# A change to a kernel

A Trainium2 kernel in Tile. Each change is traced through the code before it is run; then its result is given, and at the end why.

## The inputs

From the reference program:

~~~python
D_MODEL = 2048
BATCH = 1
SEQ = 256
DEPTH = 1
N_META = 16
HEAD_DIM = 128
FOX_HEADS = 8
SB_HEADS = 8
FOX_WIDTH = FOX_HEADS * HEAD_DIM
SB_WIDTH = SB_HEADS * HEAD_DIM
D_FF = 5632
Q_BLOCK = 128
RMS_EPS = 1e-6
FFN_RESIDUAL_WEIGHT = 0.5
FORGET_BIAS_INIT = 3.0
IN_SIZES = [FOX_WIDTH, FOX_WIDTH, FOX_WIDTH, FOX_HEADS,
            SB_WIDTH, SB_WIDTH, SB_WIDTH,
            D_MODEL, D_MODEL]
IN_PROJ_WIDTH = sum(IN_SIZES)
IN_SPLIT_POINTS = [int(v) for v in np.cumsum(IN_SIZES)[:-1]]
kernel_name = "hybrid_fox_stickbreak_macaron"
_drawn_inputs = setup_inputs
def setup_inputs(seed: int = 0) -> dict:
    key = jax.random.key(seed)
    ks = jax.random.split(key, 20)
    f32 = jnp.float32
    nrm = lambda k, shape, fan_in: jax.random.normal(k, shape, f32) * (fan_in ** -0.5)
    gain = lambda k, shape: 1.0 + 0.02 * jax.random.normal(k, shape, f32)
    return {
        "x": jax.random.normal(ks[0], (BATCH, SEQ, D_MODEL), f32),
        "meta_tokens": jax.random.normal(ks[1], (N_META, D_MODEL), f32),
        "ffn1_norm": gain(ks[2], (DEPTH, D_MODEL)),
        "ffn1_w_gate": nrm(ks[3], (DEPTH, D_MODEL, D_FF), D_MODEL),
        "ffn1_w_up": nrm(ks[4], (DEPTH, D_MODEL, D_FF), D_MODEL),
        "ffn1_w_down": nrm(ks[5], (DEPTH, D_FF, D_MODEL), D_FF),
        "mix_norm": gain(ks[6], (DEPTH, D_MODEL)),
        "w_in": nrm(ks[7], (DEPTH, D_MODEL, IN_PROJ_WIDTH), D_MODEL),
        "b_forget": FORGET_BIAS_INIT + 0.1 * jax.random.normal(ks[8], (DEPTH, FOX_HEADS), f32),
        "fox_q_norm": gain(ks[9], (DEPTH, FOX_HEADS, HEAD_DIM)),
        "fox_k_norm": gain(ks[10], (DEPTH, FOX_HEADS, HEAD_DIM)),
        "w_branch_fox": nrm(ks[11], (DEPTH, FOX_WIDTH, D_MODEL), FOX_WIDTH),
        "w_branch_sb": nrm(ks[12], (DEPTH, SB_WIDTH, D_MODEL), SB_WIDTH),
        "w_out": nrm(ks[13], (DEPTH, D_MODEL, D_MODEL), D_MODEL),
        "ffn2_norm": gain(ks[14], (DEPTH, D_MODEL)),
        "ffn2_w_gate": nrm(ks[15], (DEPTH, D_MODEL, D_FF), D_MODEL),
        "ffn2_w_up": nrm(ks[16], (DEPTH, D_MODEL, D_FF), D_MODEL),
        "ffn2_w_down": nrm(ks[17], (DEPTH, D_FF, D_MODEL), D_FF),
    }
def setup_inputs(seed=0):
    import zlib
    import numpy as np
    out = dict(_drawn_inputs(seed))
    spreads = {}
    factors = {'ffn1_norm': 6.221,
     'mix_norm': 5.869,
     'b_forget': 19.374,
     'fox_q_norm': 8.0,
     'fox_k_norm': 8.0,
     'ffn2_norm': 7.493}
    for name, (base, spread) in spreads.items():
        noise = np.random.default_rng([zlib.crc32(name.encode()), seed]).standard_normal(out[name].shape)
        drawn = base * np.exp(spread * noise) if base else spread * noise
        out[name] = __import__('jax').numpy.asarray(drawn.astype(out[name].dtype))
    for name, factor in factors.items():
        out[name] = (out[name] * factor).astype(out[name].dtype)
    return out
~~~

## The kernel

This version passes the check below. Parts that the changes do not touch are left out, as marked.

~~~python
from contextlib import ExitStack
import concourse.bass as bass
import concourse.tile as tile
from concourse import mybir
from concourse._compat import with_exitstack
from concourse.masks import make_identity
F32 = mybir.dt.float32
F32R = mybir.dt.float32r
AF = mybir.ActivationFunctionType
ALU = mybir.AluOpType
AX = mybir.AxisListType
PSUM = bass.MemoryType.PSUM
DRAM = bass.MemoryType.DRAM
P = 128
D = 2048
KT = D // P
DFF = 5632
FT = DFF // P
NR = 256
NM = 16
NT = NR + NM
HD = 128
EPS = 1e-6
NEG = -(2.0 ** 100)
SCALE = HD ** -0.5
LN_EXP = "natural_log_exp_and_others"
V_BUFS = 24
SLOT = 1152
RAW_BUFS = 5
SPLIT_BUFS = 3
LOAD_AHEAD = 6
SECOND_AHEAD = 9
SUMS_PACE = 0.94
SUMS_FROM = 20
PRE_BUFS = 9
F_BUFS = 8
SPLIT_AHEAD = 2
class Block:
    def __init__(self, w, row0, kts, col0, cols, rhs, n, evac, by_token=False, before=None, stacked=0):
        self.stacked = stacked
        self.w, self.row0, self.kts, self.col0, self.cols = w, row0, kts, col0, cols
        self.rhs, self.n, self.evac, self.by_token, self.before = rhs, n, evac, by_token, before
@with_exitstack
def hybrid_layer(ctx: ExitStack, tc: tile.TileContext, x, meta_tokens, ffn1_norm, ffn1_w_gate, ffn1_w_up,
                 ffn1_w_down, mix_norm, w_in, b_forget, fox_q_norm, fox_k_norm, w_branch_fox, w_branch_sb,
                 w_out, ffn2_norm, ffn2_w_gate, ffn2_w_up, ffn2_w_down, out):
    nc = tc.nc
    act, dve, pe = nc.scalar, nc.vector, nc.tensor
    out = out[0]
    cp = ctx.enter_context(tc.tile_pool(name="const", bufs=1))
    phases = []
    def phase(title):
        if phases:
            phases.pop().release()
        if title:
            phases.append(tc.alloc_tile_pool(name=title, reuse_waits="tile"))
    vp = ctx.enter_context(tc.tile_pool(name="vals", bufs=V_BUFS))
    wp = ctx.enter_context(tc.tile_pool(name="weights", bufs=SPLIT_BUFS))
    tp = ctx.enter_context(tc.tile_pool(name="temps", bufs=1))
    psp = ctx.enter_context(tc.tile_pool(name="psum", bufs=8, space=PSUM))
    dp = ctx.enter_context(tc.tile_pool(name="scratch", bufs=1, space=DRAM))
    phase("sums")
    uid = [0]
    def name(tag):
        uid[0] += 1
        return f"{tag}_{uid[0]}"
    def slot(shape, dt):
        return vp.tile(shape, dt, tag="v", name=name("v"))
    class Wide:
        def __init__(self):
            t = slot([P, SLOT], F32R)
            a, b = (t[:, c:c + 2 * NT].rearrange("p (m t) -> p m t", m=2) for c in (32, SLOT - 2 * NT))
            self.of = ((a[:, 0, :], a[:, 1, :], a), (b[:, 1, :], b[:, 0, :], b))
    class Even:
        def __init__(self, n):
            t = slot([P, 2, 2, n], F32R)
            self.of = [(t[:, i, 0, :], t[:, i, 1, :], t[:, i, :, :]) for i in range(2)]
            self.tile = t
    def operand(n):
        return Wide() if n == NT else Even(n)
    def temp(shape, dt, tag, bufs=1):
        return tp.tile(shape, dt, tag=tag, name=name(tag), bufs=bufs)
    def ptile(shape, dt, tag, bufs=1):
        return phases[-1].tile(shape, dt, tag=tag, name=name(tag), bufs=bufs)
    def aux():
        return psp.tile([P, 512], F32, tag="ps", name=name("aux"))
    def const(shape, dt, tag):
        return cp.tile(shape, dt, tag=tag, name=tag)
    lanes = {k: [] for k in ("misc", "prep", "attend", "turn")}
    waits = dict.fromkeys(lanes, 0)
    def tick():
        for k, lane in lanes.items():
            if waits[k]:
                waits[k] -= 1
            while lane and not waits[k]:
                try:
                    waits[k] = next(lane[0]) or 1
                except StopIteration:
                    lane.pop(0)
    def drain(*which):
        while any(lanes[k] for k in which):
            tick()
    ident = const([P, P], F32, "ident")
    make_identity(nc, ident)
    ones = const([P, P], F32, "ones")
    nc.gpsimd.memset(ones[:], 1.0)
    eps_c = const([P, 1], F32, "eps")
    nc.gpsimd.memset(eps_c[:], EPS)
    grow = const([64, P], F32, "grow")
    grow1 = const([16, P], F32, "grow1")
    nc.scalar.dma_start(grow1[:], ffn1_norm.rearrange("o (k p) -> (o k) p", p=P))
    for i, g in enumerate((ffn1_norm, mix_norm, ffn2_norm)):
        nc.gpsimd.dma_start(grow[16 * i:16 * i + 16, :], g.rearrange("o (k p) -> (o k) p", p=P))
    nc.gpsimd.dma_start(grow[48:56, :], fox_q_norm[0])
    nc.gpsimd.dma_start(grow[56:64, :], fox_k_norm[0])
    bfg = const([8, 1], F32, "bfg")
    nc.gpsimd.dma_start(bfg[:], b_forget.rearrange("o h -> h o"))
    exps = []
    def tables():
        return tc.keep_in_program_order(act.preload_act_table_set(LN_EXP)).ins
    gcol1 = const([P, 16], F32, "gcol1")
    gcol = const([P, 64], F32, "gcol")
    gq = const([P, 8], F32, "gq")
    def other_constants():
        yield 8
        g_ps = aux()
        pe.transpose(g_ps[:, :64], grow[:], ident[:64, :64])
        dve.tensor_copy(gcol[:], g_ps[:, :64])
        dve.tensor_scalar(gq[:], gcol[:, 48:56], SCALE, None, op0=ALU.mult)
        yield
    ac = {}
    def open_attention():
        phase("attention")
        for n in ("onesr", "urev", "urevm", "negone"):
            ac[n] = ptile([P, P], F32R, n)
        ac["smask"] = ptile([P, 2, NR], F32, "smask")
        ac["pw"] = ptile([P, 2, 384], F32, "pw")
        nc.gpsimd.memset(ac["pw"][:, :, NT:], 0.0)
        lanes["misc"].append(attention_constants())
    def attention_constants():
        tc.keep_in_program_order(dve.tensor_copy(ac["onesr"][:], ones[:]))
        tc.keep_in_program_order(dve.tensor_scalar(ac["negone"][:], ones[:], -1.0, None, op0=ALU.mult))
        nc.gpsimd.memset(ac["smask"][:], 0.0)
        strictly_before(ac["smask"], NEG)
        yield 4
        t = ptile([P, 2, NT], F32, "F3")
        nc.gpsimd.memset(t[:, :, :P], 0.0)
        nc.gpsimd.memset(t[:, 0, :P], -1.0)
        nc.gpsimd.affine_select(t[:, 0, :P], t[:, 0, :P], pattern=[[-1, P]], compare_op=ALU.is_ge,
# ... lines 150 to 161 left out
    def strictly_before(t, fill):
        for i in range(2):
            nc.gpsimd.affine_select(t[:, i, :], t[:, i, :], pattern=[[1, NR]], compare_op=ALU.is_gt,
                                    fill=fill, base=-128 * i, channel_multiplier=-1)
    def split(hi, lo, src):
        act.activation(hi, src, AF.Copy)
        dve.tensor_tensor(lo, src, hi.bitcast(F32), op=ALU.subtract)
    def rsqrt_newton(dst, y, half):
        dve.tensor_tensor(dst, y, y, op=ALU.mult)
        dve.tensor_tensor(dst, dst, half, op=ALU.mult)
        dve.scalar_tensor_tensor(dst, dst, 1.5, y, op0=ALU.add, op1=ALU.mult)
    def split_stacked(hi, lo, src, n, p0):
        act.activation(hi, src, AF.Copy)
        dve.tensor_tensor(lo[:, :n], src[:, :n], hi[:, :n].bitcast(F32), op=ALU.subtract)
        stack(hi[:, n:], src[:, n:], p0)
    def stack(hi, src, p0):
        ps = slice(p0, p0 + 32)
        dve.tensor_tensor(hi[ps], src[ps], hi[ps].bitcast(F32), op=ALU.subtract)
    def copies_of_meta(t, c):
        nc.gpsimd.memset(t[:, c + NM:c + P], 0.0)
        to = t[:, c + 32:c + 96].rearrange("p (a b) -> p a b", a=2)[:, :, :NM]
        nc.gpsimd.tensor_copy(to, t[:, c:c + NM].unsqueeze(1).to_broadcast([P, 2, NM]))
    def pair(t, k):
        return t.of[k % 2][:2]
    class Norm:
        def __init__(self, g0, n, wide=True):
            self.g0, self.n, self.wide = g0, n, wide
            self.parts = []
            self.acc = temp([P, NT], F32, "sqacc")
            self.done, self.then, self.lag = False, None, 11
            self.r = temp([P, NT], F32, "rbc", bufs=2) if wide else None
            self.rtok = temp([P, 2], F32, "rtok", bufs=2)
        def tile_of(self, kt):
            if kt % 2 == 0:
                self.parts.append(operand(self.n))
            return pair(self.parts[kt // 2], kt)
        def add(self, kt, src):
# ... lines 199 to 206 left out
            else:
                s = temp([P, NT], F32, "sq", bufs=2)[:, :self.n]
                act.activation(s, src, AF.Square)
                dve.tensor_tensor(acc, acc, s, op=ALU.add)
# ... lines 211 to 213 left out
        def finish(self):
            if self.wide:
                self.by_feature()
                yield 2
            self.by_token()
            self.done = True
            yield 1
            if self.then:
                yield from self.then()
        def by_token(self):
            ps = aux()
            for i in range(2):
                pe.matmul(ps[:, i:i + 1], self.acc[:, i * P:(i + 1) * P], ones[:, :1], start=True, stop=True)
            half = temp([P, 4], F32, "st", bufs=4)
            y = temp([P, 4], F32, "st", bufs=4)
            dve.tensor_scalar(half[:, :2], ps[:, :2], -0.5 / D, -0.5 * EPS, op0=ALU.mult, op1=ALU.add)
            with tc.issue_after(tables()):
                act.activation(y[:, :2], ps[:, :2], AF.Ln, scale=1.0 / D, bias=eps_c[:])
            act.activation(y[:, :2], y[:, :2], AF.Exp, scale=-0.5)
            rsqrt_newton(self.rtok[:], y[:, :2], half[:, :2])
        def by_feature(self):
            n, ps = self.n, aux()
            pe.matmul(ps[:, :n], ones[:], self.acc[:, :n], start=True, stop=True)
            y = temp([P, NT], F32, "sq", bufs=2)[:, :n]
            half = temp([P, NT], F32, "half")[:, :n]
            with tc.issue_after(tables()):
                act.activation(y, ps[:, :n], AF.Ln, scale=1.0 / D, bias=eps_c[:])
            act.activation(y, y, AF.Exp, scale=-0.5)
            dve.tensor_scalar(half, ps[:, :n], -0.5 / D, -0.5 * EPS, op0=ALU.mult, op1=ALU.add)
            rsqrt_newton(self.r[:, :n], y, half)
        def rhs(self, kt):
            return self.parts[kt // 2].of[kt % 2]
    res = [slot([P, 4, NT], F32) for _ in range(4)]
    def resid(kt):
        return res[kt // 4][:, kt % 4, :]
# ... lines 249 to 257 left out
    def load_x(c):
        t = slot([P, 2, 256], F32)
        q = nc.sync.dma_start(t[:], x[0][:, c * 256:(c + 1) * 256].rearrange("(t p) d -> p t d", p=P))
        xs.append(t)
        return q
    def load_meta(h):
        return nc.sync.dma_start(ms[:, h, :],
                                 meta_tokens[:, h * 1024:(h + 1) * 1024].rearrange("t (k p) -> k t p", p=P))
    def warm_up(n):
        p = aux()
        for i in range(n):
            pe.matmul(p[:, :P], warm, warm, start=True, stop=True)
    def first_gains():
        g_ps = aux()
        pe.transpose(g_ps[:, :16], grow1[:], ident[:16, :16])
        dve.tensor_copy(gcol1[:], g_ps[:, :16])
    def first_meta(p, h):
        pe.transpose(p[:, h * P:(h + 1) * P], ms[:, h, :], ident[:])
        ks = slice(h * KT // 2, (h + 1) * KT // 2)
        t = p[:, :2 * P].rearrange("p (k t) -> p k t", t=NM)[:, ks, :]
        g = gcol1[:][:, ks].unsqueeze(2).to_broadcast([P, KT // 2, NM])
        dve.tensor_tensor(mgain[:, ks, :], t, g, op=ALU.mult)
    def first_transposes(c):
        ps = [aux(), aux()]
        for i in range(2):
            for j in range(2):
                pe.transpose(ps[i][:, j * P:(j + 1) * P], xs[c][:, j, i * P:(i + 1) * P], ident[:])
        return ps
    def first_parts(kt, p):
        hi, lo = norm1.tile_of(kt)
        g = gcol1[:, kt:kt + 1]
        act.activation(hi[:, :NR], p[:, :NR], AF.Copy, scale=g)
        dve.scalar_tensor_tensor(lo[:, :NR], p[:, :NR], g, hi[:, :NR].bitcast(F32), op0=ALU.mult, op1=ALU.subtract)
    def first_meta_parts(c):
        for kt in (2 * c, 2 * c + 1):
            src = mgain[:, kt, :]
            hi, lo = (a[:, NR:] for a in pair(norm1.parts[c], kt))
            act.activation(hi, src, AF.Copy)
            dve.tensor_tensor(lo, src, hi.bitcast(F32), op=ALU.subtract)
    def first_residual(c, ps):
        for i in range(2):
            dve.tensor_copy(resid(2 * c + i)[:, :NR], ps[i][:, :NR])
    def first_norm(c):
        ps = first_transposes(c)
        for i in range(2):
            first_parts(2 * c + i, ps[i])
        first_meta_parts(c)
        split_unit(c)
        first_residual(c, ps)
        for i in {1: (0, 1), 4: (4, 5), 5: (6,), 6: (7,), 7: ()}.get(c, (c,)):
            first_squares(i)
        if c == 2:
            meta_squares()
# ... lines 311 to 314 left out
        ps = first_transposes(0)
# ... lines 316 to 328 left out
    def first_squares(c):
        for j in range(2):
            s = temp([P, 256], F32, "sq", bufs=2)
            act.activation(s[:], xs[c][:, j, :], AF.Square, accum_out=sums[:, j, c:c + 1])
    def meta_squares():
        dve.tensor_reduce(msel, ident[:].rearrange("p (k t) -> p t k", t=NM), axis=AX.X, op=ALU.add)
        for h in range(2):
            s = temp([P, 256], F32, "sq", bufs=2)
            act.activation(s[:, :P], ms[:, h, :], AF.Square, accum_out=msum[:, h:h + 1])
    def first_factors():
        a = temp([P, 4], F32, "st", bufs=4)
        y = temp([P, 4], F32, "st", bufs=4)
        half = temp([P, 4], F32, "st", bufs=4)
        pm = aux()
        for h in range(2):
            pe.matmul(pm[:NM, :1], msel, msum[:, h:h + 1], start=h == 0, stop=h == 1)
        dve.memset(a[:], 1.0)
        dve.tensor_reduce(a[:, 0:2], sums[:, 0:2, :], axis=AX.X, op=ALU.add)
        dve.tensor_copy(a[:NM, 2:3], pm[:NM, :1])
        act.activation(y[:], a[:], AF.Ln, scale=1.0 / D, bias=eps_c[:])
        act.activation(y[:], y[:], AF.Exp, scale=-0.5)
        dve.tensor_scalar(half[:], a[:], -0.5 / D, -0.5 * EPS, op0=ALU.mult, op1=ALU.add)
        rsqrt_newton(a[:], y[:], half[:])
        diag = temp([P, NT], F32, "half")
        for j in range(2):
            dve.tensor_scalar(diag[:, j * P:(j + 1) * P], ident[:], a[:, j:j + 1], None, op0=ALU.mult)
        dve.tensor_scalar(diag[:NM, NR:NT], ident[:NM, :NM], a[:NM, 2:3], None, op0=ALU.mult)
        yield 11
        p = aux()
        pe.matmul(p[:, :NR], ones[:], diag[:, :NR], start=True, stop=True)
        pe.matmul(p[:, NR:NT], ones[:NM, :], diag[:NM, NR:NT], start=True, stop=True)
        dve.tensor_copy(norm1.r[:], p[:, :NT])
        norm1.done = True
        yield 2
    blocks = []
    def turn(u, dest, t0):
        yield 6
        for j0 in range(0, 4, 2):
            p = aux()
            for j in range(2):
                for i in range(2):
                    c = (j0 + j) * P
                    pe.transpose(p[:, (2 * j + i) * P:(2 * j + i + 1) * P], u[:, i, c:c + P], ident[:])
            h = operand(NR)
            split(h.tile[:, :, 0, :], h.tile[:, :, 1, :], p[:].rearrange("p (j t) -> p j t", j=2))
            dest[(t0 + j0) // 2] = h
            yield 2
    def ffn(norm_of, n, wg, wu, wd, parts, down):
        hs = {}
        def gate_up(part, tiles):
            for b0 in range(0, len(tiles), 4):
                sil = {}
                def begin(b0=b0, sil=sil):
                    sil["t"] = slot([P, 4, n], F32)
                def ev_gate(j, ps, sil=sil):
                    s = sil["t"][:, j, :]
                    assert norm_of().done
                    dve.tensor_tensor(s, ps[:, :n], norm_of().r[:, :n], op=ALU.mult)
                    act.activation(s, s, AF.Silu)
                def ev_up(j, ps, b0=b0, sil=sil, part=part):
                    if j % 2 == 0:
                        hs[part, b0 + j] = operand(n)
                    hi, lo = pair(hs[part, b0 + j // 2 * 2], j)
                    s = sil["t"][:, j, :]
                    u = temp([P, NT], F32, "sq", bufs=2)[:, :n]
                    dve.tensor_tensor(u, ps[:, :n], norm_of().r[:, :n], op=ALU.mult)
                    dve.tensor_tensor(u, u, s, op=ALU.mult)
                    split(hi, lo, u)
                rhs = lambda kt: norm_of().rhs(kt)
                col = tiles[b0] * P
                gate_begin = begin
                def ev_gate0(j, ps, begin=gate_begin, ev=ev_gate):
                    if j == 0:
                        begin()
                    ev(j, ps)
                blocks.append(Block(wg, 0, KT, col, 512, rhs, n, ev_gate0))
                blocks.append(Block(wu, 0, KT, col, 512, rhs, n, ev_up))
        t0 = 0
        for part, count in enumerate(parts):
            tiles = list(range(t0, t0 + count))
            gate_up(part, tiles)
            for c in range(4):
                def rhs(kt, part=part):
                    return hs[part, kt // 2 * 2].of[kt % 2]
                blocks.append(Block(wd, t0 * P, count, c * 512, 512, rhs, n,
                                    (lambda j, ps, part=part, c=c: down(part, c, j, ps))))
            t0 += count
    norms = {}
    PARTS = (24, 20)
    def down1(part, c, j, ps):
        kt = 4 * c + j
        r = resid(kt)
        dve.scalar_tensor_tensor(r, ps[:, :NT], 0.5, r, op0=ALU.mult, op1=ALU.add)
        if part == len(PARTS) - 1:
            if kt == 0:
                norms["mix"] = Norm(16, NT)
            norms["mix"].add(kt, r)
    ffn(lambda: norm1, NT, ffn1_w_gate[0], ffn1_w_up[0], ffn1_w_down[0], PARTS, down1)
    wi = w_in[0]
    mix = lambda: norms["mix"]
    mrhs = lambda kt: mix().rhs(kt)
    rreal = lambda: mix().r[:, :NR]
    negc_d = dp.tile([8, NT], F32, tag="negc", name="negc")
    cq = const([P, 2, 8], F32, "cq")
    def ev_forget(j, ps):
        z = ptile([8, NT], F32, "t528", bufs=4)
        a = ptile([8, NT], F32, "t528", bufs=4)
        c = ptile([8, NT], F32, "t528", bufs=4)
        act.activation(a[:], ps[32:40, :NT], AF.Copy)
        dve.tensor_tensor(z[:], a[:], ps[:8, :NT], op=ALU.add)
        dve.tensor_tensor(z[:], z[:], mix().r[:8, :], op=ALU.mult)
        dve.tensor_scalar(z[:], z[:], bfg[:], None, op0=ALU.add)
        act.activation(a[:], z[:], AF.Abs)
        act.activation(a[:], a[:], AF.Exp, scale=-1.0)
        act.activation(a[:], a[:], AF.Ln, bias=1.0)
        dve.scalar_tensor_tensor(z[:], z[:], 0.0, a[:], op0=ALU.min, op1=ALU.subtract)
        dve.tensor_tensor_scan(c[:, NR:], ones[:8, :NM], z[:, NR:], 0.0, op0=ALU.mult, op1=ALU.add)
        for i in range(2):
            s = slice(i * P, (i + 1) * P)
            last = c[:, NT - 1:NT] if i == 0 else c[:, P - 1:P]
            dve.tensor_tensor_scan(c[:, s], ones[:8, :], z[:, s], last, op0=ALU.mult, op1=ALU.add)
        dve.tensor_scalar(a[:], c[:], -1.0, None, op0=ALU.mult)
        nc.gpsimd.dma_start(negc_d[:], a[:])
        lanes["misc"].append(columns(c))
    def columns(c):
        yield 12
        pc = aux()
        for i in range(2):
            pe.transpose(pc[:, i * 8:(i + 1) * 8], c[:, i * P:(i + 1) * P], ident[:8, :8])
        dve.tensor_copy(cq[:].rearrange("p a h -> p (a h)"), pc[:, :16])
    heads = {}
    def fox_evac(which, h0):
        def ev(j, ps):
            if which == "q":
                heads["f", h0 + j] = slot([P, 912], F32)
            t = heads["f", h0 + j]
            if which == "q":
                dve.tensor_tensor(t[:, NT:NT + NR], ps[:, :NR], rreal(), op=ALU.mult)
            elif which == "k":
                dve.tensor_tensor(t[:, :NT], ps[:, :NT], mix().r[:], op=ALU.mult)
            else:
                dve.tensor_tensor(t[:, 528:528 + NT], ps[:, :NT], mix().r[:], op=ALU.mult)
                copies_of_meta(t, 784)
                start_head(fox_prep, fox_attend, h0 + j, t)
        return ev
    def sb_evac(which, h0):
        def ev(j, ps):
            if which == "q":
                heads["s", h0 + j] = slot([P, 1024], F32)
            t = heads["s", h0 + j]
            if which == "q":
                dve.scalar_tensor_tensor(t[:, 384:640], ps[:, :NR], SCALE, rreal(), op0=ALU.mult, op1=ALU.mult)
            elif which == "k":
                dve.tensor_tensor(t[:, :NT], ps[:, :NT], mix().r[:], op=ALU.mult)
                copies_of_meta(t, NR)
            else:
                dve.tensor_tensor(t[:, 640:640 + NT], ps[:, :NT], mix().r[:], op=ALU.mult)
                copies_of_meta(t, 640 + NR)
                start_head(sb_prep, sb_attend, h0 + j, t)
        return ev
    o_slots = {}
    def o_of(kind, h):
        if (kind, h // 2) not in o_slots:
            o_slots[kind, h // 2] = operand(NR)
        return pair(o_slots[kind, h // 2], h)
    def values(v):
        pv = aux()
        for i in range(3):
            pe.transpose(pv[:, i * P:(i + 1) * P], v[:, i * P:(i + 1) * P], ident[:])
        vh = ptile([P, 384], F32R, "vh", bufs=2)
        vl = ptile([P, 384], F32R, "vl", bufs=2)
        split_stacked(vh[:], vl[:], pv[:, :384], 2 * P, 64)
        return vh, vl
    def times_values(kind, h, vh, vl, wh, wl):
        po = aux()
        n = 0
        for i in range(3):
            ks = slice(i * P, (i + 1) * P)
            for a, b in ((vh, wh), (vh, wl), (vl, wh))[:1 if i == 2 else 3]:
                pe.matmul(po[:, :NR], a[:, ks], b[:, i * NR:(i + 1) * NR], start=n == 0, stop=n == 6)
                n += 1
        return po
    def start_head(prep, attend, h, t):
        parts = {}
        lanes["prep"].append(prep(h, t, parts))
        lanes["attend"].append(attend(h, t, parts))
    ready = []
    def room():
        return len(ready) < 2
    def hold(parts):
        while "kq" not in parts or "v" not in parts:
            yield 1
    def fox_prep(h, t, parts):
        while not room():
            yield 1
        ready.append(h)
        nck = ptile([P, 2, NT], F32, "nck", bufs=2)
        nc.gpsimd.dma_start(nck[:, 1, :], negc_d[h:h + 1, :].partition_broadcast(P))
        nc.gpsimd.tensor_copy(nck[:, 0, NR:], nck[:, 1, NR:])
        for i in range(2):
            nc.gpsimd.affine_select(nck[:, i, :NR], nck[:, 1, :NR], pattern=[[-1, NR]], compare_op=ALU.is_ge,
                                    fill=NEG, base=128 * i, channel_multiplier=1)
        parts["nck"] = nck
        kq = t[:, :528]
        sq = ptile([P, 528], F32, "t528", bufs=4)
        act.activation(sq[:], kq, AF.Square)
        yield 1
        sh = ptile([P, 640], F32R, "kqh", bufs=2)
        sl = ptile([P, 640], F32R, "kql", bufs=2)
        split(sh[:, :528], sl[:, :528], sq[:])
        yield 4
        pk, pq = aux(), aux()
        for i, a in enumerate((sh, sl)):
            pe.matmul(pk[:, :NT], ac["onesr"][:], a[:, :NT], start=i == 0, stop=i == 1)
            pe.matmul(pq[:, :NR], ac["onesr"][:], a[:, NT:528], start=i == 0, stop=i == 1)
        y = ptile([P, 528], F32, "t528", bufs=4)
        half = ptile([P, 528], F32, "t528", bufs=4)
        act.activation(y[:, :NT], pk[:, :NT], AF.Ln, scale=1.0 / HD, bias=eps_c[:])
        dve.tensor_scalar(half[:, :NT], pk[:, :NT], -0.5 / HD, -0.5 * EPS, op0=ALU.mult, op1=ALU.add)
        act.activation(y[:, NT:], pq[:, :NR], AF.Ln, scale=1.0 / HD, bias=eps_c[:])
        dve.tensor_scalar(half[:, NT:], pq[:, :NR], -0.5 / HD, -0.5 * EPS, op0=ALU.mult, op1=ALU.add)
        yield 2
        act.activation(y[:], y[:], AF.Exp, scale=-0.5)
        yield 2
        kqn = ptile([P, 528], F32, "t528", bufs=4)
        dve.tensor_tensor(kqn[:], y[:], y[:], op=ALU.mult)
        dve.tensor_tensor(kqn[:], kqn[:], half[:], op=ALU.mult)
        yield 2
        dve.scalar_tensor_tensor(kqn[:], kqn[:], 1.5, y[:], op0=ALU.add, op1=ALU.mult)
        dve.scalar_tensor_tensor(kqn[:, :NT], t[:, :NT], gcol[:, 56 + h:57 + h], kqn[:, :NT],
                                 op0=ALU.mult, op1=ALU.mult)
        dve.scalar_tensor_tensor(kqn[:, NT:], t[:, NT:528], gq[:, h:h + 1], kqn[:, NT:],
                                 op0=ALU.mult, op1=ALU.mult)
        yield 3
        hi = ptile([P, 640], F32R, "kqh", bufs=2)
        lo = ptile([P, 640], F32R, "kql", bufs=2)
        split(hi[:, :528], lo[:, :528], kqn[:])
        yield 3
        parts["v"] = values(t[:, 528:912])
        yield 5
        parts["kq"] = hi, lo
    def fox_attend(h, t, parts):
        pw = ac["pw"]
        yield from hold(parts)
        hi, lo = parts["kq"]
        vh, vl = parts["v"]
        for i in range(2):
            qs = slice(NT + i * P, NT + (i + 1) * P)
            s = aux()
            pe.matmul(s[:, :NT], hi[:, qs], hi[:, :NT], start=True, stop=False)
            pe.matmul(s[:, :NT], hi[:, qs], lo[:, :NT], start=False, stop=False)
            pe.matmul(s[:, :NT], lo[:, qs], hi[:, :NT], start=False, stop=True)
            lg = temp([P, NT], F32, "sq", bufs=2)
            dve.scalar_tensor_tensor(lg[:], parts["nck"][:, i, :], cq[:, i, h:h + 1], s[:, :NT], op0=ALU.add, op1=ALU.add)
            st = temp([P, 4], F32, "st", bufs=4)
            dve.tensor_reduce(st[:, 0:1], lg[:], axis=AX.X, op=ALU.max, negate=True)
            exps.append(act.activation(pw[:, i, :NT], lg[:], AF.Exp, bias=st[:, 0:1], accum_out=st[:, 1:2]))
            yield 2
            dve.reciprocal(st[:, 2:3], st[:, 1:2])
            dve.tensor_scalar(pw[:, i, :NT], pw[:, i, :NT], st[:, 2:3], None, op0=ALU.mult)
            to = pw[:, i, NR + 32:NR + 96].rearrange("p (a b) -> p a b", a=2)[:, :, :NM]
            dve.tensor_copy(to, pw[:, i, NR:NT].unsqueeze(1).to_broadcast([P, 2, NM]))
        yield 7
        pa, pb = aux(), aux()
        wh = ptile([P, 3 * NR], F32R, "R3", bufs=2)
        wl = ptile([P, 3 * NR], F32R, "R3", bufs=2)
        for kt in range(3):
            d = pb if kt == 2 else pa
            for i in range(2):
                c = (kt % 2) * NR + i * P
                pe.transpose(d[:, c:c + P], pw[:, i, kt * P:(kt + 1) * P], ident[:])
        split(wh[:, :512], wl[:, :512], pa[:])
        act.activation(wh[:, 512:], pb[:, :NR], AF.Copy)
        stack(wh[:, 512:], pb[:, :NR], 32)
        yield 7
        po = times_values("f", h, vh, vl, wh, wl)
        oh, ol = o_of("f", h)
        split(oh, ol, po[:, :NR])
        ready.remove(h)
    def sb_prep(h, t, parts):
        while not room():
            yield 1
        ready.append(h)
        hi = ptile([P, 640], F32R, "kqh", bufs=2)
        lo = ptile([P, 640], F32R, "kql", bufs=2)
        split(hi[:], lo[:], t[:, :640])
        yield 4
        parts["v"] = values(t[:, 640:1024])
        yield 4
        parts["kq"] = hi, lo
    def sb_attend(h, t, parts):
        yield from hold(parts)
        hi, lo = parts["kq"]
        vh, vl = parts["v"]
        za, zb = aux(), aux()
        def mm(o, a, b, start=False, stop=False):
            pe.matmul(o, a, b, start=start, stop=stop, skip_group_check=True)
        q = slice(384, 640)
        for kt in range(3):
            ks = slice(kt * P, (kt + 1) * P)
            o = zb[:, :NR] if kt == 2 else za[:, kt * NR:(kt + 1) * NR]
# ... lines 630 to 667 left out
        wh = ptile([P, 3 * NR], F32R, "R3", bufs=2)
# ... lines 669 to 676 left out
    def gate_evac(kind, c):
        def ev(i, ps):
            if i == 0:
                gates[kind, c] = slot([P, 2, 512], F32)
            dve.tensor_scalar(gates[kind, c][:, i, :], ps[:], mix().rtok[:, i:i + 1], None, op0=ALU.mult)
        return ev
    merged = {}
    def branch_evac(kind, c):
        def ev(i, ps):
            g = gates[kind, c]
            dve.tensor_tensor(g[:, i, :], g[:, i, :], ps[:], op=ALU.mult)
            if kind == "s":
                dve.tensor_tensor(g[:, i, :], g[:, i, :], gates["f", c][:, i, :], op=ALU.add)
                if i == 1:
                    lanes["turn"].append(turn(g, merged, 4 * c))
        return ev
    def out_evac(c):
        def ev(j, ps):
            kt = 4 * c + j
            r = resid(kt)
            dve.tensor_tensor(r[:, :NR], r[:, :NR], ps[:, :NR], op=ALU.add)
            if kt == 0:
                norms["ffn2"] = Norm(32, NR)
                norms["ffn2"].then, norms["ffn2"].lag = normal_forms, 4
            norms["ffn2"].add(kt, r)
        return ev
    def open_gates(kind):
        drain("prep", "attend")
        def sigmoids():
            for c in range(4):
                g = gates[kind, c]
                with tc.issue_after(exps[-1].ins):
                    act.activation(g[:], g[:], AF.Sigmoid)
                yield 10
            if kind == "f":
                tables()
        lanes["misc"].append(sigmoids())
        if kind == "s":
            phase("second half-step")
            nc.gpsimd.memset(ptile([P, 48], F32, "shift")[:], 0.0)
    def branch_rhs(kind):
        return lambda kt: o_slots[kind, kt // 2].of[kt % 2]
    def merged_rhs(kt):
        return merged[kt // 2].of[kt % 2]
    for g in range(2):
        blocks.append(Block(wi, 0, KT, g * 512, 512, mrhs, NR, fox_evac("q", 4 * g)))
# ... lines 723 to 743 left out
    SEVENS = (2, 3, 4, 5, 6, 7, 8, 9, 10)
    PART = (3, 2, 2, 2, 1, 1)
    acc = {}
    forms = {}
    def residual_by_token():
        for c in range(4):
            acc[c] = slot([P, 2, 512], F32)
            for i in range(2):
                ps = aux()
                for j in range(4):
                    pe.transpose(ps[:, j * P:(j + 1) * P], resid(4 * c + j)[:, i * P:(i + 1) * P], ident[:])
                act.activation(acc[c][:, i, :], ps[:], AF.Copy)
                yield 1
# ... lines 757 to 768 left out
        def x(i, k, c):
            return res[2 * k + c][:, :, i * P:(i + 1) * P]
        def pool():
            return fslot if len(forms) < 4 else slot
        def plain(n, i, k):
            f = pool()
            hi, lo = forms[n] = f([P, 8, P], F32R), f([P, 8, P], F32R)
            for c in range(2):
                split(hi[:, 4 * c:4 * c + 4, :], lo[:, 4 * c:4 * c + 4, :], x(i, k, c))
                yield 2
        def summed(n, t, a, b, op):
            f = pool()
            hi, lo = forms[n] = f([P, 8, P], F32R), f([P, 8, P], F32R)
            for c in range(2):
                cs = slice(4 * c, 4 * c + 4)
                dve.tensor_tensor(t[:, cs, :], a(c), b(c), op=op)
                yield 1
                split(hi[:, cs, :], lo[:, cs, :], t[:, cs, :])
                yield 2
# ... lines 788 to 800 left out
    free = {"g0": False}
    def fslot(shape, dt):
        return ptile(shape, dt, "f", F_BUFS)
    def down2(last, c, i, ps):
        a = acc[c][:, i, :]
        w = 256 if last and c == 3 else 512
        for k in range(0, 512, w):
            ks = slice(k, k + w)
            dve.scalar_tensor_tensor(a[:, ks], ps[:, ks], 0.5, a[:, ks], op0=ALU.mult, op1=ALU.add)
            if last:
                q = nc.sync if k else nc.scalar
                q.dma_start(out[i * P:(i + 1) * P, c * 512 + k:c * 512 + k + w], a[:, ks])
# ... lines 813 to 816 left out
        def ev_gate(i, ps):
            if i == 0:
                u["t"] = slot([P, 2, 512], F32)
            assert norms["ffn2"].done
            act.activation(u["t"][:, i, :], ps[:], AF.Silu, scale=factor(i))
        def ev_up(i, ps):
            s = u["t"][:, i, :]
            if g == 0:
                dve.scalar_tensor_tensor(s, ps[:], factor(i), s, op0=ALU.mult, op1=ALU.mult)
                free["g0"] = i == 1
            else:
                dve.tensor_tensor(s, ps[:], s, op=ALU.mult)
            if i == 1:
                lanes["turn"].append(turn(u["t"], hs2, 4 * g))
        def rhs(kt):
            if g == 0:
                return norms["ffn2"].rhs(kt)
            return [[forms[f"a{i + 1}{kt // 8 + 1}"][m][:, kt % 8, :] for i in range(2)] for m in range(2)]
        return [Block(w[0], 0, KT, g * 512, 512, rhs, NR, ev, True)
                for w, ev in ((ffn2_w_gate, ev_gate), (ffn2_w_up, ev_up))]
    def down_blocks(t0, count, last):
        return [Block(ffn2_w_down[0], t0 * P, count, c * 512, 512,
                      lambda kt: hs2[(t0 + kt) // 2].of[kt % 2], NR,
                      lambda i, ps, c=c: down2(last, c, i, ps), True) for c in range(4)]
    class Group:
        ORDER = ([("p1", u) for u in range(4)] + [("p5", u) for u in range(4)]
                 + [(p, u) for u in range(4) for p in ("p6", "p2", "p4")]
                 + [("p3", u) for u in range(4)] + [("p7", u) for u in range(4)])
        FORM = {"p1": "a11", "p2": "a12", "p3": "s4", "p4": "a22", "p5": "s1", "p6": "s2", "p7": "s3"}
        BANK = {"p1": "a", "p6": "a", "p7": "a", "p5": "c", "p3": "c", "p2": "b", "p4": "d"}
        SUM = {"p5": 0, "p7": 1, "p6": 2}
        def __init__(self, g):
            self.g, self.banks, self.t, self.sums = g, {}, {}, {}
        def source(self, p, u):
            if p in self.SUM:
                return self.sums[self.SUM[p], u][:].rearrange("p (k c) -> p k c", k=2)
            w, half = {"p1": (ffn2_w_gate, 0), "p2": (ffn2_w_gate, 1), "p3": (ffn2_w_up, 1)}[p]
            return weights_of(w[0], half, u, self.g)
        def products(self, p, u, wh, wl):
            k = self.BANK[p]
            if k not in self.banks:
                self.banks[k] = psp.tile([P, 512], F32, tag="ps", name=name("acc"))
# ... lines 859 to 861 left out
            for i in range(2):
                kt = 2 * u + i
                for m, (a, b) in enumerate(((xh, wh), (xh, wl), (xl, wh))):
                    pe.matmul(ps[:], a[:, kt, :], b[:, i, :], start=fresh and kt == 0 and m == 0,
                              stop=kt == 7 and m == 2, skip_group_check=True)
            if u == 3:
                getattr(self, p)(ps)
        def p1(self, ps):
            self.gate, self.up = slot([P, 2, 512], F32), slot([P, 2, 512], F32)
            act.activation(self.gate[:, 0, :], ps[:], AF.Copy)
        def p5(self, ps):
            act.activation(self.up[:, 1, :], ps[:], AF.Copy)
        def p6(self, ps):
            act.activation(self.up[:, 0, :], ps[:], AF.Copy)
        def p2(self, ps):
            t = self.gate[:, 0, :]
            dve.tensor_tensor(t, t, ps[:], op=ALU.add)
            act.activation(t, t, AF.Silu)
        def p4(self, ps):
            act.activation(self.gate[:, 1, :], ps[:], AF.Copy)
        def p3(self, ps):
            t = self.up[:, 0, :]
            dve.tensor_tensor(t, t, ps[:], op=ALU.add)
            dve.tensor_tensor(t, t, self.gate[:, 0, :], op=ALU.mult)
        def p7(self, ps):
            t, s = self.up[:, 1, :], self.gate[:, 1, :]
            dve.tensor_tensor(s, ps[:], s, op=ALU.subtract)
            act.activation(s, s, AF.Silu)
            dve.tensor_tensor(t, t, ps[:], op=ALU.add)
            dve.tensor_tensor(t, t, s, op=ALU.mult)
            lanes["turn"].append(turn(self.up, hs2, 4 * self.g))
    def weights_of(w, half, u, g):
        r = (8 * half + 2 * u) * P
        return w[r:r + 2 * P, g * 512:(g + 1) * 512].rearrange("(k p) c -> p k c", p=P)
    groups = {g: Group(g) for g in SEVENS}
    def weight_sums():
        last = None
        def store(group, u, ts, i):
            d = dp.tile([P, 1024], F32, tag=f"sum{group.g}_{i}_{u}", name=f"sum{group.g}_{i}_{u}")
            nc.sync.dma_start(d[:], ts[i][:].rearrange("p k c -> p (k c)"))
            group.sums[i, u] = d
        def add(ts, i):
            t1, t3, t2 = ts
            if i == 0:
                dve.tensor_tensor(t1[:], t3[:], t1[:], op=ALU.subtract)
            elif i == 1:
                dve.tensor_tensor(t3[:], t2[:], t3[:], op=ALU.subtract)
            else:
                dve.tensor_tensor(t2[:], t2[:], t1[:], op=ALU.subtract)
        work = [(group, u) for group in groups.values() for u in range(4)]
        for group, u in work + [(None, 0)]:
            ts = []
            for i, (w, half) in enumerate(((ffn2_w_gate, 0), (ffn2_w_up, 0), (ffn2_w_up, 1))):
                if group:
                    t = ptile([P, 2, 512], F32, "pre", PRE_BUFS)
                    with tc.issue_after(newest[0]):
                        nc.sync.dma_start(t[:], weights_of(w[0], half, u, group.g))
                    ts.append(t)
                if last and i:
                    add(last[2], i)
                yield
            for i in range(3):
                if last:
                    store(*last, i)
                if group and i == 2:
                    add(ts, 0)
                yield
            last = (group, u, ts) if group else None
    ahead_sums = weight_sums()
    def units_of(bs):
        return [(b, k0, 1024 // b.cols) for b in bs for k0 in range(0, b.kts, 1024 // b.cols)]
    units = units_of(blocks)
    second = len(units)
    mixer = next(u for u, (b, _, _) in enumerate(units) if b.w is wi)
    units += units_of(plain_group(0))
    seven = [(groups[g], p, u) for g in sorted(groups) for p, u in Group.ORDER]
    starts = [4 * sum(PART[:i]) for i in range(len(PART))]
    down = [down_blocks(t0, 4 * n, t0 + 4 * n == FT) for t0, n in zip(starts, PART)]
    eight = [plain_group(1), *down]
    eight = [u for bs in eight for u in units_of(bs)]
    for g, p, u in seven:
        units.append((g, p, u))
        if p == "p2" or p in ("p5", "p3") and u % 2 or p in ("p1", "p7") and u == 1:
            units.append(eight.pop(0))
    units += eight
    raws, halves, banks, newest = {}, {}, {}, []
    def raw_tile(shape):
        if loaded >= second and loaded % 8 >= RAW_BUFS:
            return ptile(shape, F32, "raw", 8 - RAW_BUFS)
        return wp.tile(shape, F32, tag="raw", name=name("raw"), bufs=RAW_BUFS)
    def load(u):
        b, k0, n = units[u]
        if isinstance(b, Group):
            if k0 != "p4":
                t = raw_tile([P, 2, 512])
                nc.sync.dma_start(t[:], b.source(k0, n))
                raws[u] = t
            return
        t = raw_tile([P, n, b.cols])
        rows = slice(b.row0 + k0 * P, b.row0 + (k0 + n) * P)
        q = nc.sync.dma_start(t[:], b.w[rows, b.col0:b.col0 + b.cols].rearrange("(k p) c -> p k c", p=P))
        newest[:] = [q.ins]
        raws[u] = t
    def split_unit(u):
        b, k0, n = units[u]
        if isinstance(b, Group):
            wh, wl = (wp.tile([P, 2, 512], F32R, tag=t, name=name(t)) for t in ("wh", "wl"))
            raw = b.t.pop(k0) if k0 == "p4" else raws.pop(u)
            act.activation(wh[:], raw[:], AF.Copy)
            if k0 == "p6":
                b.t["p4"] = raw
            elif k0 == "p2":
                t = b.t["p4"]
                dve.tensor_tensor(t[:], t[:], raw[:], op=ALU.subtract)
            dve.tensor_tensor(wl[:], raw[:], wh[:].bitcast(F32), op=ALU.subtract)
            halves[u] = (wh, wl)
            return
        wh = wp.tile([P, n, b.cols], F32R, tag="wh", name=name("wh"))
        if b.stacked:
            raw, s = raws.pop(u), b.stacked
            act.activation(wh[:], raw[:], AF.Copy)
            dve.tensor_tensor(wh[:, :, 32:32 + s], raw[:, :, :s], wh[:, :, :s].bitcast(F32), op=ALU.subtract)
            halves[u] = (wh, None)
            return
        wl = wp.tile([P, n, b.cols], F32R, tag="wl", name=name("wl"))
        split(wh[:], wl[:], raws.pop(u)[:])
        halves[u] = (wh, wl)
    def split_half(u, i):
        b, k0, n = units[u]
        if i == 0:
            halves[u] = tuple(wp.tile([P, n, b.cols], F32R, tag=t, name=name(t)) for t in ("wh", "wl"))
        wh, wl = halves[u]
        split(wh[:, i, :], wl[:, i, :], raws[u][:, i, :])
    def first_products(i):
        b, wh, wl = blocks[0], *halves[0]
        if i == 0:
            banks[b] = [psp.tile([P, 512], F32, tag="ps", name=name("acc")) for _ in range(4)]
        x = b.rhs(i)
        for w, m in ((wh, 0), (wh, 1), (wl, 0)):
            for j in range(4):
                pe.matmul(banks[b][j][:, :NT], w[:, i, j * P:(j + 1) * P], x[m],
                          start=i == 0 and w is wh and m == 0, stop=False)
    def products(u):
        b, k0, n = units[u]
        wh, wl = halves.pop(u)
        if isinstance(b, Group):
            b.products(k0, n, wh, wl)
            tick()
            return
        outs = 2 if b.by_token else b.cols // P
        if k0 == 0:
            if b.before:
                b.before()
            banks[b] = [psp.tile([P, 512], F32, tag="ps", name=name("acc")) for _ in range(outs)]
        wide = not b.by_token and b.n == NR
        for j in range(outs):
            ps = banks[b][j]
            cs = slice(j * P, (j + 1) * P)
            if wide:
                xs_of = [b.rhs(k0 + i) for i in range(n)]
                for i, x in enumerate(xs_of):
                    pe.matmul(ps[:].rearrange("p (a t) -> p a t", a=2), wh[:, i, cs], x[2][:, :, :NR],
                              start=k0 + i == 0, stop=False, skip_group_check=True)
                for i, x in enumerate(xs_of):
                    pe.matmul(ps[:, :NR], wl[:, i, cs], x[0][:, :NR], start=False, stop=k0 + i == b.kts - 1,
                              skip_group_check=True)
            for i in range(0 if wide else n):
# ... lines 1029 to 1038 left out
                for m, (o, a, c) in enumerate(terms):
                    pe.matmul(o, a, c, start=first and m == 0, stop=last and m == len(terms) - 1)
            if wide and k0 + n == b.kts:
                t = temp([P, NR], F32, "sum", bufs=2)
                act.activation(t[:], ps[:, NR:2 * NR], AF.Copy)
# ... lines 1044 to 1052 left out
        if k0 + n == b.kts:
            del banks[b]
    loaded = done = 0
    held = []
    sums_due = 0.0
    def first_block():
        while held:
            evac, j, ps = held.pop(0)
            evac(j, ps)
            yield 1
    def ahead(u):
        nonlocal loaded, done, sums_due
        if SUMS_FROM <= u < mixer - 2:
            sums_due += SUMS_PACE
            while sums_due >= 1:
                sums_due -= 1
                next(ahead_sums, None)
        while loaded < min(len(units), u + (LOAD_AHEAD if u < second else SECOND_AHEAD)):
            load(loaded)
            loaded += 1
        while done < min(len(units), u + 1 + SPLIT_AHEAD):
            split_unit(done)
            done += 1
    def load_first():
        b, k0, n = units[0]
        t = wp.tile([P, n, b.cols], F32, tag="raw", name=name("raw"), bufs=RAW_BUFS)
        for k in range(n):
            nc.scalar.dma_start(t[:, k, :], b.w[k * P:(k + 1) * P, :b.cols])
        raws[0] = t
# ... lines 1082 to 1086 left out
    for c in range(1, KT // 2):
        with tc.issue_after(meta.ins):
            load_x(c)
            load(c)
    loaded = KT // 2
    with tc.manual_schedule(engines={act.engine, dve.engine}):
        act.preload_act_table_set(LN_EXP)
# ... lines 1094 to 1108 left out
    assert not any(lanes.values())
    assert next(ahead_sums, None) is None and not any(g.t for g in groups.values())
    phase(None)
_INS = ['x', 'meta_tokens', 'ffn1_norm', 'ffn1_w_gate', 'ffn1_w_up', 'ffn1_w_down', 'mix_norm', 'w_in',
        'b_forget', 'fox_q_norm', 'fox_k_norm', 'w_branch_fox', 'w_branch_sb', 'w_out', 'ffn2_norm',
        'ffn2_w_gate', 'ffn2_w_up', 'ffn2_w_down']
_OUTS = [((1, 256, 2048), 'float32')]
def kernel(**inputs):
# ... lines 1117 to 1123 left out
    for name in _INS:
        a = _np.ascontiguousarray(inputs[name])
        arrays[f"in_{name}_dram"] = a
        args.append(nc.dram_tensor(f"in_{name}_dram", a.shape, _mybir.dt.from_np(a.dtype), kind="ExternalInput").ap())
    for i, (shape, dtype) in enumerate(_OUTS):
        dt = _mybir.dt.from_np(_np.dtype(dtype))
        args.append(nc.dram_tensor(f"out_{i}_dram", shape, dt, kind="ExternalOutput").ap())
# ... lines 1131 to 1136 left out
~~~

## The check

Each version is built for the chip and then run in the instruction-level simulator with its race detector on. The run must end, and the outputs must be finite and agree with the reference within bounds. A version can fail by a data race, a semaphore race, a deadlock, NaN or inf, wrong values, a read of memory that it has not written, or a refusal by the build. The simulator fills memory that was never written with NaN and refuses most reads of bytes that still belong to an earlier tile. Tile gives a tile its slot at its first write; tiles of one tag take their slots in the order in which the code first writes them, while other ready work may be reordered; a deadlock over slots is found when the kernel is built. The race detector takes semaphore waits and drains, with what follows from them, as order. Queue order serves between TensorE's matmuls and transposes, except in the row-tile case below; on another engine it does not order a compute instruction's write after an earlier compute instruction's read, whatever the distance. It also counts as data races, when nothing orders them, two engines on one PSUM bank and 32-partition quadrant, reads included; two matmuls from different row tiles of one tiling mode into one bank and quadrant; and two Pool instructions in which different Q7 cores both read or both write the same 16 partitions, the cores being counted from each operand's start partition. A wait on an engine's compute instruction covers its earlier compute instructions. Most reads of SBUF or PSUM bytes last written under another tensor's name are refused, padding included.

## Change 1, to the kernel above

~~~diff
--- before.py
+++ after.py
@@ -24,9 +24,10 @@
 NEG = -(2.0 ** 100)
 SCALE = HD ** -0.5
 LN_EXP = "natural_log_exp_and_others"
-V_BUFS = 24
-SLOT = 1152
-RAW_BUFS = 5
+V_BUFS = 23
+SLOT = 1280
+RAW_BUFS = 4
+RAWS = 6
 SPLIT_BUFS = 3
 LOAD_AHEAD = 6
 SECOND_AHEAD = 9
@@ -69,8 +70,8 @@
     class Wide:
         def __init__(self):
             t = slot([P, SLOT], F32R)
-            a, b = (t[:, c:c + 2 * NT].rearrange("p (m t) -> p m t", m=2) for c in (32, SLOT - 2 * NT))
-            self.of = ((a[:, 0, :], a[:, 1, :], a), (b[:, 1, :], b[:, 0, :], b))
+            t = t[:].rearrange("p (i m c) -> p i m c", i=2, m=2)[:, :, :, :NT]
+            self.of = [(t[:, i, 0, :], t[:, i, 1, :], t[:, i, :, :]) for i in range(2)]
     class Even:
         def __init__(self, n):
             t = slot([P, 2, 2, n], F32R)
@@ -414,7 +415,7 @@
                                     (lambda j, ps, part=part, c=c: down(part, c, j, ps))))
             t0 += count
     norms = {}
-    PARTS = (24, 20)
+    PARTS = (16, 16, 12)
     def down1(part, c, j, ps):
         kt = 4 * c + j
         r = resid(kt)
@@ -431,9 +432,9 @@
     negc_d = dp.tile([8, NT], F32, tag="negc", name="negc")
     cq = const([P, 2, 8], F32, "cq")
     def ev_forget(j, ps):
-        z = ptile([8, NT], F32, "t528", bufs=4)
-        a = ptile([8, NT], F32, "t528", bufs=4)
-        c = ptile([8, NT], F32, "t528", bufs=4)
+        z = ptile([8, NT], F32, "t528", bufs=3)
+        a = ptile([8, NT], F32, "t528", bufs=3)
+        c = ptile([8, NT], F32, "t528", bufs=3)
         act.activation(a[:], ps[32:40, :NT], AF.Copy)
         dve.tensor_tensor(z[:], a[:], ps[:8, :NT], op=ALU.add)
         dve.tensor_tensor(z[:], z[:], mix().r[:8, :], op=ALU.mult)
@@ -522,7 +523,7 @@
         while not room():
             yield 1
         ready.append(h)
-        nck = ptile([P, 2, NT], F32, "nck", bufs=2)
+        nck = ptile([P, 2, NT], F32, "nck", bufs=1)
         nc.gpsimd.dma_start(nck[:, 1, :], negc_d[h:h + 1, :].partition_broadcast(P))
         nc.gpsimd.tensor_copy(nck[:, 0, NR:], nck[:, 1, NR:])
         for i in range(2):
@@ -530,7 +531,7 @@
                                     fill=NEG, base=128 * i, channel_multiplier=1)
         parts["nck"] = nck
         kq = t[:, :528]
-        sq = ptile([P, 528], F32, "t528", bufs=4)
+        sq = ptile([P, 528], F32, "t528", bufs=3)
         act.activation(sq[:], kq, AF.Square)
         yield 1
         sh = ptile([P, 640], F32R, "kqh", bufs=2)
@@ -541,8 +542,8 @@
         for i, a in enumerate((sh, sl)):
             pe.matmul(pk[:, :NT], ac["onesr"][:], a[:, :NT], start=i == 0, stop=i == 1)
             pe.matmul(pq[:, :NR], ac["onesr"][:], a[:, NT:528], start=i == 0, stop=i == 1)
-        y = ptile([P, 528], F32, "t528", bufs=4)
-        half = ptile([P, 528], F32, "t528", bufs=4)
+        y = ptile([P, 528], F32, "t528", bufs=3)
+        half = ptile([P, 528], F32, "t528", bufs=3)
         act.activation(y[:, :NT], pk[:, :NT], AF.Ln, scale=1.0 / HD, bias=eps_c[:])
         dve.tensor_scalar(half[:, :NT], pk[:, :NT], -0.5 / HD, -0.5 * EPS, op0=ALU.mult, op1=ALU.add)
         act.activation(y[:, NT:], pq[:, :NR], AF.Ln, scale=1.0 / HD, bias=eps_c[:])
@@ -550,7 +551,7 @@
         yield 2
         act.activation(y[:], y[:], AF.Exp, scale=-0.5)
         yield 2
-        kqn = ptile([P, 528], F32, "t528", bufs=4)
+        kqn = ptile([P, 528], F32, "t528", bufs=3)
         dve.tensor_tensor(kqn[:], y[:], y[:], op=ALU.mult)
         dve.tensor_tensor(kqn[:], kqn[:], half[:], op=ALU.mult)
         yield 2
@@ -946,8 +947,8 @@
     units += eight
     raws, halves, banks, newest = {}, {}, {}, []
     def raw_tile(shape):
-        if loaded >= second and loaded % 8 >= RAW_BUFS:
-            return ptile(shape, F32, "raw", 8 - RAW_BUFS)
+        if loaded >= second and loaded % RAWS >= RAW_BUFS:
+            return ptile(shape, F32, "raw", RAWS - RAW_BUFS)
         return wp.tile(shape, F32, tag="raw", name=name("raw"), bufs=RAW_BUFS)
     def load(u):
         b, k0, n = units[u]
~~~

### Trace

1. The hunks in order.
- Constants: tag "v" goes from 24 slots of 1152 to 23 of 1280 words. Wp "raw" goes from 5 to 4. RAWS = 6 is new.
- `Wide`: four equal 320-word quarters, viewed (i, m, c), cut to 272 columns.
- `PARTS`: (24, 20) becomes (16, 16, 12).
- `ev_forget` and `fox_prep`: tag "t528" goes from 4 to 3 slots.
- `nck`: 2 to 1 slots.
- `raw_tile`: modulus 8 becomes 6, and the phase tag "raw" goes from 3 to 2 slots.

2. Is there space? The v pool was 24 x 4608 = 110592 bytes and becomes 23 x 5120 = 117760, so +7168. Wp raw gives -4096, leaving +3072 common to every phase.
- Attention: t528 gives -2112 and nck -2176, net -1216.
- Second half-step: one fewer raw tile gives -4096, net -1024.
- Sums: 9 x 4096 = 36864, net +3072, so it acts like 39936 in the old layout. The printed attention tiles were 2048 + 2048 + 3072 + 2176 + 8448 + 4352 + 6144 + 10240 + 6144 = 44672, so the sums phase stays below what already fitted.

The largest phases shrink.

3. Does the new `Wide` view stay inside its slot? 2 x 2 x 320 = 1280 = SLOT. Pair i, half m starts at word 640i + 320m and ends 272 words later; the last ends at 1232. No two views overlap. Partition is still dim 0 and every start is 4-byte aligned. Unused columns 272..319 are outside every returned view.

4. Old pair 1 stored lo before hi; the new one stores hi first. Who depends on it? The wide product writes `wh` times `x[2][:, :, :NR]` into both halves of the bank, then adds `wl` times `x[0]` to columns 0..255, and the second half is copied to a temp, evidently to be added. Hi*hi and hi*lo are summed whichever half holds them. Terms for n = NT are partly left out in `products`; the printed `first_products` uses x[0] and x[1] by meaning. `pair` returns `[:2]`, in (hi, lo) order for both i. No printed line takes `.tile` from a Wide: `turn` uses `operand(NR)`, an Even.

5. `PARTS` sums to 44 = FT, and each count is a multiple of 4. Groups of four leave no partial block. Down blocks have 16, 16, 12 k-tiles, 8, 8, 6 units each. Row starts are 0, 16P, 32P. The hs key is `(part, b0 + j)`, read as `(part, kt // 2 * 2)`: part 2 writes keys 0..10 and reads 0..10. `part == len(PARTS) - 1` is now 2, so the mixing norm reads the residual after all three additions.

6. Does the weight-sum generator still finish before its phase closes? Gate and up: 11 x 2 x 8 = 176 units. Down: 4 x (8 + 8 + 6) = 88. Mixer = 264, as before. Units 20..261 are 242, times 0.94 gives 227 calls. The generator yields 37 x 6 = 222 times, and call 223 ends it. The closing assert holds.

7. V slots in the first FFN: residual 4, norm1 8, hs 8, sil 1, total 21 of 23. The same count for the old 24-tile part gives 25 against 24, so this accounting is not an undercount of what passed. Last down: 4 + 6 + 8 = 18. Start: 8 x tiles, 4 residual and 8 norm operands make 20, plus slots in lines left out; sil is written only after `norm1.done`, when the x tiles have had their reads.

8. V slots in the second FFN. Ten units of `eight` go into each seven-product group. Down 0 has 24 units: 4 in g3, 10 in g4, 10 in g5. At `p5` of g5 the live tiles may be acc 4, forms 8, hs2 10 (g0..g4), gate 1, up 1 = 24 if a21 sits in the f slots. With 23, can `up` wait for ever? The first hs2 slot is freed by down unit 19, placed after p2's u = 1. That unit needs acc, hs2, weights and free banks; none needs `up`. p6, p2 and p4 use banks a, b and d; only p3 needs p5's evacuation of bank c, and p3 comes later. Other ready work may pass the blocked copy, so this is a stall rather than a cycle.

9. V slots in the mixer. With 4 residual, 8 mix, 4 o_s, 4 gates f and 3 gates s, the count is 23; the fourth gate s is first written in the evacuation after the last gate block's products, when mix operands can go. The block order is left out in part, so the head phase cannot be counted exactly. A head slot is released by prep's reads, which do not themselves need an o slot. This remains the least settled place.

10. T528 with 3: `sq` is read by its split before `y`, `half` and `kqn` coexist, exactly three. Preps run one at a time in their lane. In `ev_forget`, z, a, c are three; a and z free at once and c is held until `columns`, 12 ticks on. If `kqn` waited for c, the transpose of c needs only c and a PSUM slot, and pk and pq are freed through y and half. No cycle.

11. Nck with 1: the DMA for head h+1 must wait for attend h's second `lg`. Attend h needs kq and v from prep h, finished in code before prep h+1 starts, and DVE, ACT and PE work; nothing on Pool queued behind the DMA. The release wait covers the overwrite, so no race.

12. Raw tiles: indices 4, 5 mod 6 go to the phase pool (2 slots), 0..3 to wp (4 slots). The p6 tile is held through p2 and one eight unit until p4's split. With p6 at index 4, p2 takes 5 and the eight unit 0: two phase slots suffice. With p6 at 0, three of four wp slots are held. The p4 unit loads nothing. `loaded >= second` is first true about five units before `second`, after `open_gates("s")` opened the phase for the last branch work.

13. Weighing: no printed line gives a wrong value, an unwritten read or an illegal operand. Slots lost are answered by Tile's release waits. The riskiest new access is the single `nck` tile and the 23-slot v rotation; the first is closed by `yield from hold(parts)`, which depends on nothing of the next head, the second by down unit 19 not needing `up`. A slot deadlock in the partly hidden mixer is the remaining risk. The forecast is a pass.

Verdict before the run: it passes the check (chance of passing: 77 in 100).

### Result

The version passed the check. It also gave the right result on a Trainium2 chip.

## Why change 1 passed

A near version deadlocked:

~~~text
DeadlockException: Deadlock detected!
Tile v_487_3618 (needed by I-3622, InstActivation from kernel.py::168) is waiting for a slot of tag 'v' of pool 'vals' (bufs=23); all of that tag's slots are held by v_136_854, v_139_877, v_1_97, v_205_1392, v_208_1415, v_276_1949, v_279_1972, v_2_98, v_31_169, v_346_2505, v_349_2528, v_3_99, v_40_215, v_417_3062, v_420_3085, v_455_3346, v_49_256, v_4_100, v_58_310, v_65_359, v_74_412, v_81_461, v_93_529.
Tile sq_491_3642 (needed by I-3643, InstTensorTensor from kernel.py::395) is waiting for a slot of tag 'sq' of pool 'temps' (bufs=2); all of that tag's slots are held by sq_488_3619, sq_489_3630.
[cut]
~~~

From that version to this one:

~~~diff
--- before.py
+++ after.py
@@ -416,5 +416,5 @@
             t0 += count
     norms = {}
-    PARTS = (24, 20)
+    PARTS = (16, 16, 12)
     def down1(part, c, j, ps):
         kt = 4 * c + j
~~~

The place that could most easily break is the first half-step's use of tag "v". Each group of four tiles opens one `sil["t"]` slot and two `operand(n)` slots, and `hs` must live until the down blocks. With `PARTS = (16, 16, 12)` the peak is 4 residual + 8 `norm1` + 8 `hs` + 1 `sil`, or 21 of 23.

The near version differs only in `PARTS = (24, 20)`. Its message lists 23 holders. By the order of their names these are 4 residual, 8 `norm1`, 10 `hs` and `v_455_3346`, likely the sixth group's `sil`. `v_487_3618`, that group's first `hs` operand, finds no slot. The down blocks that would free `hs` need this group, and the next part still needs `norm1`. Nor can `sil` be freed. Both "sq" slots hold products j = 0 and 1, blocked behind `v_487_3618`, and `sq_491_3642` (j = 2) waits, so `sil` keeps unread columns.

The original kernel has 24 slots and passes with `PARTS = (24, 20)`. There `v_487` gets a slot, likely products 2 and 3 then finish reading `sil`, and its slot goes to the twelfth `hs` operand.

The rule comes from the code and the message: every tile live at once needs its own slot of the tag.

The trace in hindsight. The forecast was right. Step 7 decided it: 4 + 8 + 8 + 1 = 21 of 23. Step 7 left its "25 against 24" unexplained: 25 adds the twelfth `hs` operand to a `sil` slot that can already be free, so 24 slots suffice, while 23 deadlock as the near run shows. Step 13 named the `nck` tile and the second half-step as riskiest and passed over the first half-step. The result settles the doubts of steps 8, 9 and 10 for the build: no cycle over "v" or "t528" exists. Step 9 rested on a block order partly left out, and step 8 on forms made in left-out lines.

To carry over. When a pool loses a slot, recount the longest-lived group of its tag at the loop's peak, here residual, norm, all `hs` of one part and `sil`. Then ask whether the scratch tiles, here two "sq", let the holder that can be freed, here `sil`, finish its reads before the next first write.
